# A change to a kernel

A Trainium2 kernel in raw Bass. Each change is traced through the code before it is run; then its result is given, and at the end why.

## The inputs

From the reference program:

~~~python
D_MODEL = 1024
BATCH = 1
SEQ = 512
DEPTH = 2
CHUNK = 64
N_MIXERS = 2
FOX_HEADS = 16
FOX_HEAD_DIM = D_MODEL // FOX_HEADS
FOX_Q_BLOCK = 128
FOX_IN = 3 * D_MODEL + FOX_HEADS
GLA_HEADS = 4
GLA_KEY_DIM = D_MODEL // 2
GLA_VAL_DIM = D_MODEL
GLA_DK = GLA_KEY_DIM // GLA_HEADS
GLA_DV = GLA_VAL_DIM // GLA_HEADS
GLA_GATE_RANK = 16
GLA_GATE_TAU = 16.0
GLA_IN = 2 * GLA_KEY_DIM + GLA_VAL_DIM + GLA_GATE_RANK + GLA_VAL_DIM
D_FF = 4 * D_MODEL
EPS = 1e-6
N_FOX_LAYERS = (DEPTH + 1) // 2
N_GLA_LAYERS = DEPTH // 2
kernel_name = 'fox_gla_hybrid_trunk'
_drawn_inputs = setup_inputs
def setup_inputs(seed: int = 0) -> dict:
    key = jax.random.key(seed)
    ks = jax.random.split(key, 14)
    D = D_MODEL
    nrm = jax.random.normal
    x = nrm(ks[0], (BATCH, SEQ, D), jnp.float32)
    fox_w_in = nrm(ks[1], (N_FOX_LAYERS, D, FOX_IN), jnp.float32) * D ** -0.5
    fox_b_f = jax.random.uniform(ks[2], (N_FOX_LAYERS, FOX_HEADS), jnp.float32, 0.0, 3.0)
    fox_w_out = nrm(ks[3], (N_FOX_LAYERS, D, D), jnp.float32) * D ** -0.5
    gla_w_in = nrm(ks[4], (N_GLA_LAYERS, D, GLA_IN), jnp.float32) * D ** -0.5
    gla_w_gate_up = nrm(ks[5], (N_GLA_LAYERS, GLA_GATE_RANK, GLA_KEY_DIM), jnp.float32) * GLA_GATE_RANK ** -0.5
    gla_b_gate = 0.1 * nrm(ks[6], (N_GLA_LAYERS, GLA_KEY_DIM), jnp.float32)
    gla_norm_g = 1.0 + 0.05 * nrm(ks[7], (N_GLA_LAYERS, GLA_DV), jnp.float32)
    gla_w_out = nrm(ks[8], (N_GLA_LAYERS, GLA_VAL_DIM, D), jnp.float32) * GLA_VAL_DIM ** -0.5
    mlp_w_up = nrm(ks[9], (DEPTH, D, D_FF), jnp.float32) * D ** -0.5
    mlp_w_down = nrm(ks[10], (DEPTH, D_FF, D), jnp.float32) * D_FF ** -0.5
    norm_mix_g = 1.0 + 0.05 * nrm(ks[11], (DEPTH, D), jnp.float32)
    norm_mlp_g = 1.0 + 0.05 * nrm(ks[12], (DEPTH, D), jnp.float32)
    norm_final_g = 1.0 + 0.05 * nrm(ks[13], (D,), jnp.float32)
    return {'x': x, 'fox_w_in': fox_w_in, 'fox_b_f': fox_b_f, 'fox_w_out': fox_w_out,
            'gla_w_in': gla_w_in, 'gla_w_gate_up': gla_w_gate_up, 'gla_b_gate': gla_b_gate,
            'gla_norm_g': gla_norm_g, 'gla_w_out': gla_w_out,
            'mlp_w_up': mlp_w_up, 'mlp_w_down': mlp_w_down,
            'norm_mix_g': norm_mix_g, 'norm_mlp_g': norm_mlp_g, 'norm_final_g': norm_final_g}
def setup_inputs(seed=0):
    import zlib
    import numpy as np
    out = dict(_drawn_inputs(seed))
    spreads = {}
    factors = {'gla_b_gate': 2.983, 'gla_norm_g': 3.142}
    for name, (base, spread) in spreads.items():
        noise = np.random.default_rng([zlib.crc32(name.encode()), seed]).standard_normal(out[name].shape)
        drawn = base * np.exp(spread * noise) if base else spread * noise
        out[name] = __import__('jax').numpy.asarray(drawn.astype(out[name].dtype))
    for name, factor in factors.items():
        out[name] = (out[name] * factor).astype(out[name].dtype)
    return out
~~~

## The kernel

This version passes the check below. Parts that the changes do not touch are left out, as marked.

~~~python
from contextlib import ExitStack
import concourse.bass as bass
from concourse import mybir
F32 = mybir.dt.float32
F32R = mybir.dt.float32r
BF16 = mybir.dt.bfloat16
I32 = mybir.dt.int32
U8 = mybir.dt.uint8
ALU = mybir.AluOpType
ACT = mybir.ActivationFunctionType
ds = bass.ds
P = 128
S = 512
TB = S // P
D = 1024
KT = D // P
# ... lines 17 to 23 left out
GLA_H = 4
GLA_K = D // 2
DK = GLA_K // GLA_H
DV = D // GLA_H
# ... lines 28 to 32 left out
LEVELS = 7
# ... lines 34 to 39 left out
OFF = [P * t * (t + 1) // 2 for t in range(TB)]
# ... lines 41 to 45 left out
LEVEL_BANK = (0, 1)
QK_BANK = (0, 6)
GAIN = (0, 2, 1, 3)
SLOTS = 4
UNIT = 2048
V_U = ((0, 1), (3, 4))
QK_U = (2, 5, 6, 7, 8, 9, 10, 11)
# ... lines 53 to 55 left out
GROUPS = DFF // D
WINO_UNITS = 11
U0, U1, U2, U3, W11, T1, T2, W22, T3, W21, T4 = range(WINO_UNITS)
HI_SLOT = (0, 1, 3, 1, 2, 0, 1, 2, 0, 1, 2)
STAGE = (0, 1, 2, 0, 3, 3, 3, 0, 1, 2, 3)
# ... lines 61 to 65 left out
PRODUCTS = ((W11, A_11, 4), (T1, A_R1, 6), (T2, A_S2, 4), (W22, A_S4, 6), (T3, A_S3, 4), (W21, A_12, 2), (T4, A_22, 4))
SUMS = ((0, 0, 1), (2, 1, 1), (0, 1, -1), (0, 1, 1), (2, 1, -1), (0, 0, 1), (2, 0, 1))
HB = 2 * P
GLA_U = MLP0_U + GROUPS * WINO_UNITS
GLA_OUT_U = GLA_U + 3 * GLA_H
MLP1_U = GLA_OUT_U + 4
UNITS = MLP1_U + GROUPS * WINO_UNITS
GQK_U = (GLA_U, GLA_U + 4, GLA_U + 6, GLA_U + 9)
GV_U = ((GLA_U + 1, GLA_U + 2), (GLA_U + 7, GLA_U + 8))
# ... lines 75 to 83 left out
LOADS_AFTER = {0: (6, 8, 7), 4: (9,), 6: (10,), 8: (11,), 10: (12,), 12: (13,), 14: (14,)}
MOVES = 6
# ... lines 86 to 91 stand in the diff
    return 3 + t if pair == 0 else 4 + t % 2
def goT_bank(k):
# ... lines 94 to 98 left out
def slot_of(c):
    if c < MLP0_U:
        return FOX_SLOT[c]
    return (c - GLA_U) % SLOTS
def loads_of(c):
    return 0 if c == 0 else 4 if c in QK_U else 2 if c in GQK_U else 1
# ... lines 105 to 111 stand in the diff
    slot = dict(loads)[unit]
    of_slot = [u for u, at in loads if at == slot]
    return loaded((MLP0_U, MLP1_U)[layer] - 1, slot) + of_slot.index(unit) + 1, LOADS_PER_SLOT[slot], slot
# ... lines 115 to 127 left out
        self.eng, self.sem, self.n, self.turns = eng, sem, 0, 0
    def enter(self, turn, per):
        self.turns, self.per, self.at = turn * per, per, self.n
# ... lines 131 to 137 left out
def fox_gla_trunk(nc, x, fox_w_in, fox_b_f, fox_w_out, gla_w_in, gla_w_gate_up, gla_b_gate,
# ... lines 139 to 144 left out
    gla_in_d = gla_w_in.rearrange("a (k p) n -> (a p) k n", p=P)
    gla_out_d = gla_w_out.rearrange("a (k p) n -> (a p) k n", p=P)
    up_d = mlp_w_up.rearrange("a (k p) n -> a p k n", p=P)
# ... lines 148 to 155 stand in the diff
        gate_w = sb("gate_w", [P, 2, KT, RANK])
        gain = sb("gain", [P, 4, KT])
        ss = sb("ss", [P, 2, TB])
        rstd = sb("rstd", [P, TB])
# ... lines 160 to 165 left out
        w_stage = sb("w_stage", [P, SLOTS, UNIT])
        w_hi = sb("w_hi", [P, SLOTS, UNIT], F32R)
        w_lo = sb("w_lo", [P, SLOTS, UNIT], F32R)
# ... lines 169 to 198 left out
        with ExitStack() as mem:
            u_raw = sb("u_raw", [P, 2, 8 * HB], at=mem)
            u_hi3 = sb("u_hi3", [P, 3, 7 * HB], F32R, mem)
            u_lo3 = sb("u_lo3", [P, 3, 7 * HB], F32R, mem)
            ge = sb("ge", [P, P], at=mem)
        with ExitStack() as mem:
# ... lines 205 to 211 stand in the diff
            kl = sb("kl", [P, 2, S], at=mem)
            restart = sb("restart", [P, TB, P], BF16, mem)
            pair_lo = sb("pair_lo", [P, S], F32R, mem)
            ones_r = sb("ones_r", [P, P], F32R, mem)
            pair_hi = gates_split[:].rearrange("p k n -> p (k n)")
            with ExitStack() as gates:
                zT = sb("zT", [P, S], F32R, gates)
                gup = sb("gup", [P, GLA_K], F32R, gates)
                only = sb("only", [P, TB, P], at=gates)
# ... lines 221 to 228 stand in the diff
        gate_w_loaded, bf_loaded = sem("gate_w_loaded"), sem("bf_loaded")
        gup_loaded, gn_loaded, fgain_loaded = sem("gup_loaded"), sem("gn_loaded"), sem("fgain_loaded")
        out_stored, fgain_scaled = sem("out_stored"), sem("fgain_scaled")
        w_loaded = [sem(f"w_loaded{s}") for s in range(SLOTS)]
# ... lines 233 to 235 left out
        w_hi_made, w_lo_made, w_begun = sem("w_hi_made"), sem("w_lo_made"), sem("w_begun")
# ... lines 237 to 272 left out
        gv_done, gv_copied, r_done, tanh_made, silu_made = (
            sem("gv_done"), sem("gv_copied"), sem("r_done"), sem("tanh_made"), sem("silu_made"))
        half_diff, diff_made, decay_made, ql_made, level_done, level_kept, orstd_made = (
            sem("half_diff"), sem("diff_made"), sem("decay_made"), sem("ql_made"), sem("level_done"),
            sem("level_kept"), sem("orstd_made"))
        since_exp, qsince_made, tail_diff, tail_exp, ktail_made, tail_turned, tailT_made = (
# ... lines 279 to 284 stand in the diff
        def fp(ap):
            return ap.bitcast(F32)
        def flat(ap):
            return ap.rearrange("p c n -> p (c n)")
        probs, pT_hi, pT_lo = w_stage[:, 3, 0:TRI], w_hi[:, 3, 0:TRI], w_lo[:, 3, 0:TRI]
        vo_by_head = vo[:].rearrange("p i (j f d) -> p i j f d", j=TB, f=4)
        def v_part(half, j, lo):
            part = vo_by_head[:, 1 + 4 * half:5 + 4 * half, j, :, :]
# ... lines 293 to 300 left out
        def u_parts(lo, j, first, last):
            three, slot = ((u_hi3, w_hi), (u_lo3, w_lo))[lo]
            return three[:, j, first * HB:last * HB] if j < 3 else slot[:, 3, first * HB:last * HB]
        def raw_parts(j, first, last):
# ... lines 305 to 310 stand in the diff
            return ap.rearrange("p (c n) -> p c n", c=TB)
        def halves(ap, half):
# ... lines 313 to 316 left out
        def cols(buf, slot, c, first=0):
            return buf[:, slot, first:first + KT * c].rearrange("p (k n) -> p k n", k=KT)
# ... lines 319 to 325 left out
        def _(sp):
            def load(i, per, c, dst, src):
                if c < MLP0_U:
# ... lines 329 to 343 stand in the diff
                    if j == 3:
                        sp.wait_ge(probs_turned, 3 * FOX_H)
                    load(0, 0, c, *rows_of(fox_out_d, (j % 2) * (KT // 2), (j // 2) * S, slot_of(c)))
                elif c in QK_U:
                    pair = QK_U.index(c)
                    to = w_stage[:, slot_of(c), :].rearrange("p (k a two d) -> p k a two d", k=KT, a=2, two=2)
                    if c in HEIR_OF:
                        sp.wait_ge(w_lo_made, HEIR_OF[c] + 1)
# ... lines 352 to 388 left out
            for t in range(TB):
                sp.dma_start(h[:, t, :], x_d[t]).then_inc(x_loaded[t], 16)
# ... lines 391 to 398 left out
                    load_fox(c)
            load_fox(FOX_OUT_U + 3)
# ... lines 401 to 416 stand in the diff
                sp.wait_ge(y_right, t + 1)
                sp.wait_ge(y_left, t + 1)
                sp.dma_start(out_d[t], hn[:, t, :]).then_inc(out_stored, 16)
            sp.wait_ge(y_left, TB)
            sp.dma_start(out_d[TB - 1][:, 0:S], hn[:, TB - 1, 0:S]).then_inc(out_stored, 16)
            sp.wait_ge(out_stored, 16 * (TB + 1))
        @block.gpsimd
        def _(pool):
# ... lines 425 to 489 left out
            for a in range(GLA_H):
# ... lines 491 to 496 left out
                for j in range(2):
# ... lines 498 to 500 left out
                    pool.tensor_tensor(orstd[:, two], orstd[:, two], half_rstd[:, two], ALU.mult).then_inc(orstd_made, 1)
# ... lines 502 to 504 left out
        def _(act):
            mine = Steps(act, act_step)
            for j, g in enumerate((norm_mix_g, norm_mlp_g)):
                act.dma_start(gain_rows[16 * j:16 * j + 16, :],
                              g.rearrange("l (k p) -> (l k) p", p=P)).then_inc(gain_loaded, 16)
# ... lines 510 to 517 stand in the diff
                    late = 1 if c in (GLA_U, GLA_U + 1, GLA_U + 2) else 0
# ... lines 519 to 525 stand in the diff
                if unit in (T1, T2, T3, T4):
                    act.wait_ge(t_made, g * 4 + (layer * 4 * GROUPS + (T1, T3, T2, T4).index(unit) + 1))
                else:
                    count, per, slot = wino_loaded(layer, unit)
                    act.wait_ge(w_loaded[slot], g * (16 * per) + 16 * count)
                act.activation(w_hi[:, HI_SLOT[unit], :], w_stage[:, STAGE[unit], :], ACT.Copy).then_inc(w_hi_made, 1)
            def first_up_hi(layer):
                c = (MLP0_U, MLP1_U)[layer]
                act.wait_ge(w_loaded[0], 16 * wino_loaded(layer, U0)[0])
                act.wait_ge(w_begun, c + LEFT_FOR[U0] + 1)
                act.activation(w_hi[:, 0, :], w_stage[:, 0, :], ACT.Copy).then_inc(w_hi_made, 1)
            def split_hi_half(c, half):
                slot = slot_of(c)
                part = slice(half * UNIT // 2, (half + 1) * UNIT // 2)
# ... lines 540 to 549 left out
            def first_hi(k):
                act.wait_ge(first_loaded[k], 16)
                part = slice(k * S, (k + 1) * S)
                act.activation(w_hi[:, 0, part], w_stage[:, 0, part],
                               ACT.Copy).then_inc(first_hi_made if k < KT // 2 - 1 else w_hi_made, 1)
            def last_square(half, t):
                act.wait_ge(added, ADDS - WINO_ADDS + (7 if half else 11) + t)
                part = slice(half * S, (half + 1) * S)
# ... lines 558 to 572 left out
            def late_squares(n, adds, half):
                for t in range(TB):
# ... lines 575 to 578 left out
                    part = slice(half * S, (half + 1) * S)
# ... lines 580 to 594 left out
            def mlp(layer, c):
# ... lines 596 to 637 left out
                with act.Fori(0, GROUPS - 1) as g:
                    wino(g)
                    count, per, slot = wino_loaded(layer, U0)
# ... lines 641 to 681 left out
            def keep_v(half):
                for j, b in enumerate(V_BANKS[half]):
                    act.wait_ge(v_done, half * TB + j + 1)
                    act.activation(v_part(half, j, 0), bank[b][:].rearrange("p (i a d) -> p i a d", i=4, a=2),
                                   ACT.Copy).then_inc(v_hi_made, 1)
# ... lines 687 to 693 left out
            def exps(h):
                for m, (t, b, first) in enumerate(SCORES):
                    act.wait_ge(least_made, h * TB + (m + 1 if m < 2 else TB))
                    w = (t + 1) * P
                    part = probs[:, OFF[t]:OFF[t] + w]
                    act.activation(part, part, ACT.Exp, scale=-1.0, bias=least[:, t:t + 1],
                                   accum_out=rsum[:, t:t + 1]).then_inc(exp_made, 1)
            def normalise(h):
                act.wait_ge(rinv_made, h + 1)
                for t in (1, 0):
                    part = probs[:, OFF[t]:OFF[t] + (t + 1) * P]
# ... lines 705 to 772 left out
            def keep_v(pair, t):
                act.wait_ge(gv_done, pair * TB + t + 1)
                act.wait_ge(grstd_made, 1)
                if pair:
                    act.wait_ge(go_done, 4)
                act.activation(gv[:, t, :], bank[gv_bank(pair, t)][:], ACT.Copy,
                               scale=rstd[:, t:t + 1]).then_inc(gv_copied, 1)
            def decays(a, lv):
                act.wait_ge(diff_made, a * LEVELS + lv)
                act.activation(decay[:, lv % 2, :], decay[:, lv % 2, :], ACT.Exp, scale=1.0 / TAU).then_inc(decay_made, 1)
            def decays_last(a):
                act.wait_ge(diff_made, (a + 1) * LEVELS)
                act.activation(decay[:, LEVELS % 2, 0:S // 2], decay[:, LEVELS % 2, 0:S // 2], ACT.Exp,
                               scale=1.0 / TAU).then_inc(decay_made, 1)
            def keep_pair(a, lv):
                act.wait_ge(pair_made, 2 * a + (lv > 0) + 1)
                if a == 0 and lv == 0:
# ... lines 790 to 797 stand in the diff
                    act.wait_ge(go_made, a * TB)
                for t in ts:
                    act.wait_ge(r_done, a * 2 + t // 2 + 1)
                    act.activation(silu_of(a)[:, t, :], bank[4 + t // 2][:, t % 2 * DV:(t % 2 + 1) * DV], ACT.Tanh,
                                   scale=half_rstd[:, t:t + 1]).then_inc(tanh_made, 1)
            def turn_tail(a):
                act.wait_ge(tail_turned, a + 1)
                act.activation(flat(tailT[:]), bank[2][:, 0:(TB - 1) * P], ACT.Copy).then_inc(tailT_made, 1)
# ... lines 806 to 817 left out
            def squares(a):
                for c in range(TB):
                    if c % 2 == 0:
                        act.wait_ge(go_done, a * 2 + (c // 2 + 1))
# ... lines 822 to 825 left out
            keep_v(0, 0)
            keep_v(0, 1)
            decays(0, 1)
            exps_since(0)
# ... lines 830 to 849 stand in the diff
            decays(1, 2)
            decays(1, 3)
            decays(1, 4)
            split_hi(0, 0, c + 7)
            tanhs(1)
            decays(1, 5)
            decays(1, 6)
            turn_tail(1)
# ... lines 858 to 871 stand in the diff
            decays(2, 4)
            keep_v(1, 3)
            decays(2, 5)
            decays(2, 6)
            turn_tail(2)
# ... lines 877 to 899 stand in the diff
            decays(3, 6)
            keep_goT(4)
# ... lines 902 to 907 stand in the diff
            keep_goT(6)
            keep_goT(7)
            out_slots(1, GLA_OUT_U)
# ... lines 911 to 914 left out
        def _(pe):
# ... lines 916 to 1130 left out
            def project_qk(h, ks):
# ... lines 1132 to 1144 left out
                for k in ks:
                    mm = pe.matmul(to, hi[:, k, h % 2, :], hT_lo[:, k, :], start=(k == 0), stop=False)
# ... lines 1147 to 1149 left out
                    mm = pe.matmul(to, lo[:, k, h % 2, :], hT_hi[:, k, :], start=False, stop=(k == KT - 1))
                if ks[-1] == KT - 1:
                    mm.then_inc(qk_done, 1)
            def scores(h):
# ... lines 1154 to 1157 left out
                for m, (t, bk, first) in enumerate(SCORES):
# ... lines 1159 to 1161 left out
                    a = pe.matmul(to, qb[0:FOX_HD + 2, par, mine], kb[0:FOX_HD + 2, par, 0:w], start=False, stop=True,
                                  skip_group_check=True)
# ... lines 1164 to 1175 left out
            def values(h):
# ... lines 1177 to 1183 left out
                for part in (pT_hi, pT_lo):
                    for j, at in enumerate((0, 512, 1024, 896)):
                        mm = pe.matmul(bank[1][:, j * P:], vo[:, 1 + h // 2, (2 * j + h % 2) * P:(2 * j + h % 2 + 1) * P],
# ... lines 1187 to 1240 left out
            def project_gqk(a, part, ks, before=None):
                first = QK_BANK[0] if a == 0 else QK_BANK[1]
                w = [x[:, :, part * DK:(part + 1) * DK] for x in unit(0, 0, GQK_U[a], 2 * DK)]
# ... lines 1244 to 1250 stand in the diff
                for k in ks:
                    if before:
                        before(k)
                    mm = pe.matmul(to, w[0][:, k, :], hT_lo[:, k, :], start=(k == (ks[0] if before else 0)), stop=False)
                    if k == (ks[0] if before else 0) and part == 0:
                        mm.then_inc(w_begun, 1)
                    pe.matmul(to, w[0][:, k, :], hT_hi[:, k, :], start=False, stop=False)
                    mm = pe.matmul(to, w[1][:, k, :], hT_hi[:, k, :], start=False, stop=(k == (ks[-1] if before else KT - 1)))
                if before or ks[-1] == KT - 1:
                    mm.then_inc((gq_done, gk_done)[part], 1)
            def project_gv(pair, t, kg):
# ... lines 1262 to 1264 left out
                if kg == 0:
                    if pair == 0 and t:
                        pe.wait_ge(g_abs, t)
                        pe.wait_ge(g_min, t)
                    elif pair == 0:
                        pe.wait_ge(z_scaled, 1)
# ... lines 1271 to 1284 stand in the diff
                                     range(KT), True, True, t == 0)
                if t % 2:
                    mm.then_inc(r_done, 1)
            def level(a, lv):
# ... lines 1289 to 1302 left out
                if a * (LEVELS + 1) + lv > 1:
                    pe.wait_ge(level_kept, a * (LEVELS + 1) + (lv - 1))
                for t in range(TB):
                    mm = pe.matmul(bank[LEVEL_BANK[lv % 2]][0:rows, t * w:(t + 1) * w], ks[:, t * P:t * P + rows],
                                   qs[:, t * w:(t + 1) * w], start=True, stop=True)
                mm.then_inc(level_done, 1)
            def turn_tail(a):
                pe.wait_ge(ktail_made, a + 1)
                if a:
                    pe.wait_ge(go_made, a * TB)
                for c in range(TB - 1):
# ... lines 1314 to 1336 stand in the diff
                if k < OUT_EARLY:
                    if k < 2:
                        pe.wait_ge(gk_copied, GLA_H)
                        pe.wait_ge(go_made, 3 * TB)
                    elif k < 4:
                        pe.wait_ge(silu_made, 2 * GLA_H + k - 3)
                    else:
                        pe.wait_ge(goT_lo_made, k - 3)
                else:
                    pe.wait_ge(go_made, GLA_H * TB)
                    pe.wait_ge(level_kept, GLA_H * (LEVELS + 1))
                for t in range(TB):
                    mm = pe.transpose(bank[goT_bank(k)][:, t * P:(t + 1) * P], o_all[:, t, k * P:(k + 1) * P], ident[:])
# ... lines 1350 to 1365 left out
            for t in range(TB):
                mm = pe.matmul(bank[2][:, t * P:(t + 1) * P], root[:], only[:, t, :], start=True, stop=True)
# ... lines 1368 to 1478 left out
            add_rows(0, 0, GLA_OUT_U, hT, lambda kg: pe.wait_ge(goT_lo_made, 4 * kg + 4), False,
# ... lines 1480 to 1483 left out
        def _(dve):
            mine = Steps(dve, dve_step)
# ... lines 1486 to 1492 stand in the diff
                dve.wait_ge(w_hi_made, g * WINO_UNITS + (c + unit + 1))
                unit %= WINO_UNITS
                to, at = HI_SLOT[unit], STAGE[unit]
                dve.tensor_tensor(w_lo[:, to, :], w_stage[:, at, :], fp(w_hi[:, to, :]), ALU.subtract).then_inc(w_lo_made, 1)
            def wino_sum(layer, g, unit):
# ... lines 1498 to 1500 left out
                if need is not None:
                    count, per, slot = wino_loaded(layer, need)
# ... lines 1503 to 1508 left out
            def split_lo_half(c, half):
                slot = slot_of(c)
                part = slice(half * UNIT // 2, (half + 1) * UNIT // 2)
# ... lines 1512 to 1517 left out
            def first_norm(t, half):
                dve.wait_ge(rstd_made, t + 1)
                part = slice(half * S, (half + 1) * S)
# ... lines 1521 to 1543 left out
            def first_lo(k):
# ... lines 1545 to 1548 left out
                part = slice(k * S, (k + 1) * S)
# ... lines 1550 to 1685 left out
            def keep_v(half):
                for j, b in enumerate(V_BANKS[half]):
                    dve.wait_ge(v_hi_made, half * TB + j + 1)
                    dve.tensor_tensor(v_part(half, j, 1), bank[b][:].rearrange("p (i a d) -> p i a d", i=4, a=2),
                                      fp(v_part(half, j, 0)), ALU.subtract).then_inc(v_lo_made, 1)
# ... lines 1691 to 1703 left out
            def normalise(h):
# ... lines 1705 to 1707 left out
                for t in (3, 2):
                    part = probs[:, OFF[t]:OFF[t] + (t + 1) * P]
# ... lines 1710 to 1785 left out
            def gates(a):
                dve.wait_ge(g_min, a + 1)
                dve.wait_ge(g_ln, min(a, 1) + 1)
                mine.then(dve.tensor_tensor(gb[:, a, :], gb[:, a, :], glog[:, a, :], ALU.subtract))
                dve.wait_ge(gla_filled, 4)
                dve.tensor_tensor_scan(gb[:, a, :], flat(restart[:]), gb[:, a, :], 0.0, ALU.mult, ALU.add).then_inc(gb_made, 1)
            def differences(a, lv):
                half = P >> lv
                if lv > 2 or a:
                    dve.wait_ge(ql_made, a * SCALINGS + 2 * max(lv - 2, 0))
                if lv == 2 or lv == 1 and a:
                    dve.wait_ge(pair_lo_made, 2 * a + lv - 1)
                dve.wait_ge(gb_made, a + 1)
                left, right = halves(gb[:, a, :], half)
                to_left, to_right = halves(decay[:, lv % 2, :], half)
                middle = left[:, :, half - 1:half].to_broadcast([P, S // (2 * half), half])
                dve.tensor_tensor(to_left, middle, left, ALU.subtract).then_inc(half_diff, 1)
                dve.tensor_tensor(to_right, right, middle, ALU.subtract).then_inc(diff_made, 1)
            def last_differences(a):
# ... lines 1805 to 1807 left out
                dve.tensor_tensor(to, right, left, ALU.subtract).then_inc(diff_made, 1)
            def last_decayed(a):
                dve.wait_ge(decay_made, (a + 1) * LEVELS)
                e, to = (decay[:, LEVELS % 2, j * S // 2:(j + 1) * S // 2].rearrange("p (n s) -> p n s", s=1)
                         for j in range(2))
                dve.tensor_tensor(to, halves(gk[:], 1)[0], e, ALU.mult).then_inc(ql_made, 1)
                dve.wait_ge(ql_made, (a + 1) * SCALINGS)
                dve.tensor_tensor(to, halves(gq[:], 1)[1], to, ALU.mult).then_inc(pair_made, 1)
            def pairs(a):
                dve.wait_ge(gk_copied, a + 1)
                if a:
                    dve.wait_ge(ql_made, a * SCALINGS)
                dve.tensor_tensor(decay[:, 0, :], gq[:], gk[:], ALU.mult).then_inc(pair_made, 1)
            def pairs_lo(a, lv):
                dve.wait_ge(pair_hi_made, 2 * a + (lv > 0) + 1)
                first, w = (S // 2, S // 2) if lv else (0, S)
                dve.tensor_tensor(pair_lo[:, 0:w], decay[:, lv % 2, first:first + w], fp(pair_hi[:, 0:w]),
                                  ALU.subtract).then_inc(pair_lo_made, 1)
# ... lines 1826 to 1831 stand in the diff
                dve.tensor_tensor(halves(kl[:, lv % 2, :], half)[0], halves(gk[:], half)[0], dl,
                                  ALU.mult).then_inc(ql_made, 1)
            def keep(a, lv):
                dve.wait_ge(level_done, a * (LEVELS + 1) + (lv + 1))
                if lv == 0:
                    got = by_block(bank[LEVEL_BANK[0]][:])
                    dve.tensor_tensor(attnT, got, ident[:].unsqueeze(1).to_broadcast([P, TB, P]),
                                      ALU.mult).then_inc(level_kept, 1)
                else:
                    dve.wait_ge(level_kept, a * (LEVELS + 1) + lv)
                    half = P >> lv
                    dve.memset(turn, 0.0)
                    rows = KEYS[lv]
                    dve.copy_predicated(right_halves(attnT[0:rows], half), right_halves(
                        masks[0:rows, lv - 1, :].unsqueeze(1).to_broadcast([rows, TB, P]), half),
                        bank[LEVEL_BANK[lv % 2]][0:rows, 0:S // 2].rearrange("p (c n s) -> p c n s", c=TB, s=half)).then_inc(
                            level_kept, 1)
            def tail_differences(a):
                b3 = by_block(gb[:, a, :])[:, 0:TB - 1, :]
                dve.tensor_tensor(tail[:], b3[:, :, P - 1:P].to_broadcast([P, TB - 1, P]), b3,
                                  ALU.subtract).then_inc(tail_diff, 1)
# ... lines 1853 to 1858 stand in the diff
                    to = silu_of(a)[:, 2 * j:2 * j + 2, :]
                    dve.scalar_tensor_tensor(out=to, in0=to, scalar=1.0,
                                             in1=bank[4 + j][:].rearrange("p (t n) -> p t n", t=2), op0=ALU.add,
                                             op1=ALU.mult).then_inc(silu_made, 1)
            def states(a):
                dve.wait_ge(kv_done, a + 1)
                dve.tensor_copy(state[:, 0, :], bank[2][:, 0:DV]).then_inc(state_made, 1)
                for c in range(1, TB - 1):
                    dve.wait_ge(through_made, a + 1)
                    dve.wait_ge(state_made, a * (TB - 1) + c)
# ... lines 1869 to 1890 left out
            split_lo(0, 0, GR_U[0])
            gates(0)
            differences(0, 1)
            tail_differences(0)
# ... lines 1895 to 1916 stand in the diff
            decayed(0, 6)
            last_differences(0)
            split_lo(0, 0, c + 5)
            keep(0, 5)
            last_decayed(0)
# ... lines 1922 to 1930 stand in the diff
            tail_differences(1)
# ... lines 1932 to 1937 stand in the diff
            decayed(1, 2)
            differences(1, 3)
            differences(1, 4)
            keep(1, 1)
            decayed(1, 3)
            keep(1, 2)
            decayed(1, 4)
            differences(1, 5)
# ... lines 1946 to 1951 stand in the diff
            decayed(1, 6)
            last_differences(1)
            split_lo(0, 0, c + 8)
            keep(1, 5)
            last_decayed(1)
# ... lines 1957 to 1983 stand in the diff
            decayed(2, 6)
            last_differences(2)
            split_lo(0, 0, c + 10)
            keep(2, 5)
            last_decayed(2)
# ... lines 1989 to 2008 stand in the diff
            keep(3, 1)
            decayed(3, 3)
            keep(3, 2)
# ... lines 2012 to 2017 stand in the diff
            keep_goT(1)
            keep_goT(2)
            keep_goT(3)
            differences(3, 6)
# ... lines 2022 to 2026 left out
            keep(3, 5)
            last_decayed(3)
# ... lines 2029 to 2036 stand in the diff
            keep_goT(7)
            add_slots(GLA_OUT_U, GLA_ADDS, 3, 1)
# ... lines 2039 to 2054 left out
    for i, (shape, dtype) in enumerate(_OUTS):
# ... lines 2056 to 2061 left out
~~~

## The check

Each version is built for the chip and then run in the instruction-level simulator with its race detector on. The run must end, and the outputs must be finite and agree with the reference within bounds. A version can fail by a data race, a semaphore race, a deadlock, NaN or inf, wrong values, a read of memory that it has not written, or a refusal by the build. The simulator fills memory that was never written with NaN and refuses most reads of bytes that still belong to an earlier tile.

## Change 1, to the kernel above

~~~diff
--- before.py
+++ after.py
@@ -86,6 +86,8 @@
 RUN_UP = 40
 LAST_WHOLE = FOX_H - 4
 HALVED = (7, 8, 9, 10, 11, 12, 13, 14)
+def stage_of(c):
+    return (c - GLA_U) % (SLOTS - 1) if GLA_U <= c < GLA_OUT_U + 3 else slot_of(c)
 def qk_bank(head):
     return 1 if head == 2 else 0
 def gv_bank(pair, t):
@@ -105,7 +107,7 @@
 def plain(c):
     return c < MLP0_U or GLA_U <= c < MLP1_U
 def loaded(c, slot):
-    earlier = sum(loads_of(u) for u in range(c + 1) if plain(u) and slot_of(u) == slot)
+    earlier = sum(loads_of(u) for u in range(c + 1) if plain(u) and stage_of(u) == slot)
     return earlier + (c >= GLA_U) * GROUPS * LOADS_PER_SLOT[slot]
 def wino_loaded(layer, unit):
     loads = [(u, slot) for u, slot, _ in WINO_LOADS]
@@ -148,8 +150,13 @@
     down_d = mlp_w_down.rearrange("a (k p) n -> a p k n", p=P)
     down_pairs_d = mlp_w_down.rearrange("a (k two p) n -> a p k two n", two=2, p=P)
     with ExitStack() as ctx:
+        ends = {}
         def sb(name, shape, dt=F32, at=ctx):
-            return at.enter_context(nc.sbuf_tensor(name, shape, dt))
+            tile = at.enter_context(nc.sbuf_tensor(name, shape, dt))
+            ends[name] = nc.sbuf_base
+            return tile
+        def over(name, shape, last, count):
+            return nc.alloc_sbuf_tensor_at(name, shape, F32R, offset=ends[last] - 4 * count)
         def sem(name):
             return ctx.enter_context(nc.semaphore(name))
         ident = sb("ident", [P, P])
@@ -205,7 +212,7 @@
             o_all = sb("o_all", [P, TB, D], at=mem)
             gq = sb("gq", [P, S], at=mem)
             gk = sb("gk", [P, S], at=mem)
-            gv = sb("gv", [P, TB, 2 * DV], at=mem)
+            gv = sb("gv", [P, TB, 2 * DV], F32R, mem)
             gb = sb("gb", [P, GLA_H, S], at=mem)
             decay = sb("decay", [P, 2, S], at=mem)
             ql = sb("ql", [P, 2, S // 2], at=mem)
@@ -221,8 +228,14 @@
                 root = sb("root", [P, P], at=gates)
             tail = sb("tail", [P, TB - 1, P], at=mem)
             since = sb("since", [P, TB, P], at=mem)
-            tailT = sb("tailT", [P, TB - 1, P], at=mem)
+            tailT = sb("tailT", [P, TB - 1, P], F32R, mem)
             state = sb("state", [P, TB - 1, DV], at=mem)
+        gv_lo = over("gv_lo", [P, TB, 2 * DV], "w_stage", UNIT)
+        tailT_lo = over("tailT_lo", [P, TB - 1, P], "tail", (TB - 1) * P)
+        since_lo = over("since_lo", [P, TB - 1, P], "since", (TB - 1) * P)
+        state_lo = over("state_lo", [P, TB - 1, DV], "state", (TB - 1) * DV)
+        since_hi = over("since_hi", [P, TB - 1, P], "ql", S)
+        state_hi = over("state_hi", [P, TB - 1, DV], "kl", 2 * S)
         bank = [ctx.enter_context(nc.psum_tensor(f"bank{i}", [P, S], F32)) for i in range(8)]
         x_loaded = [sem(f"x_loaded{t}") for t in range(TB)]
         gain_loaded, gain_turned, gain_made = sem("gain_loaded"), sem("gain_turned"), sem("gain_made")
@@ -279,6 +292,10 @@
             sem("since_exp"), sem("qsince_made"), sem("tail_diff"), sem("tail_exp"), sem("ktail_made"),
             sem("tail_turned"), sem("tailT_made"))
         kv_done, state_made, through_made = sem("kv_done"), sem("state_made"), sem("through_made")
+        gv_lo_made, tailT_lo_made, since_hi_made, since_lo_made = (
+            sem("gv_lo_made"), sem("tailT_lo_made"), sem("since_hi_made"), sem("since_lo_made"))
+        state_hi_made, state_lo_made, attn_hi_made, attn_lo_made = (
+            sem("state_hi_made"), sem("state_lo_made"), sem("attn_hi_made"), sem("attn_lo_made"))
         go_done, go_squared, go_made = sem("go_done"), sem("go_squared"), sem("go_made")
         go_turned, goT_hi_made, goT_lo_made = sem("go_turned"), sem("goT_hi_made"), sem("goT_lo_made")
         block = ctx.enter_context(nc.Block())
@@ -305,6 +322,7 @@
             return u_raw[:, j % 2, first * HB:last * HB]
         glog, rstd_wide, attnT = o_all[:, :, 0:S], o_all[:, :, 3 * DV:3 * DV + P], o_all[:, :, 3 * DV + P:D]
         gup_raw, z_raw = gk, gq[0:GATE_ROWS, :]
+        attn_hi, attn_lo = (ap[:, 0:S].rearrange("p (c n) -> p c n", c=TB) for ap in (pair_hi, pair_lo))
         def silu_of(a):
             return o_all[:, :, 2 * DV:3 * DV] if a < 2 else gb[:, 0:2, :].rearrange("p a (t n) -> p (a t) n", t=2)
         def by_block(ap):
@@ -329,15 +347,17 @@
                     if c in HEIR_OF:
                         sp.wait_ge(w_lo_made, HEIR_OF[c] + 1)
                 else:
-                    late = 1 if c in (GLA_U, GLA_U + 2) else 0
+                    late = 1 if c in (GLA_U, GLA_U + 2) or c >= GLA_U + SLOTS - 1 else 0
                     sp.wait_ge(w_lo_made, c - SLOTS + 1 + late)
-                sp.dma_start(dst, src).then_inc(w_loaded[slot_of(c)], 16)
+                    if c == GLA_OUT_U + 3:
+                        sp.wait_ge(go_done, 2 * GLA_H)
+                sp.dma_start(dst, src).then_inc(w_loaded[stage_of(c)], 16)
             def rows_of(src, row, first, slot):
                 return (w_stage[:, slot, :].rearrange("p (k n) -> p k n", k=KT // 2),
                         src[:, ds(row, KT // 2), first:first + S])
             def load_rows(i, per, c, src, row):
                 for j in range(4):
-                    load(i, per, c + j, *rows_of(src, row + (j % 2) * (KT // 2), (j // 2) * S, slot_of(c + j)))
+                    load(i, per, c + j, *rows_of(src, row + (j % 2) * (KT // 2), (j // 2) * S, stage_of(c + j)))
             def load_fox(c):
                 if c >= FOX_OUT_U:
                     j = c - FOX_OUT_U
@@ -401,16 +421,16 @@
             load_mlp(0, MLP0_U)
             for c in range(GLA_U, GLA_OUT_U):
                 if c in GQK_U:
-                    a, to = GQK_U.index(c), cols(w_stage, slot_of(c), 2 * DK)
+                    a, to = GQK_U.index(c), cols(w_stage, stage_of(c), 2 * DK)
                     load(0, 0, c, to[:, :, 0:DK], gla_in_d[:, :, a * DK:(a + 1) * DK])
                     sp.dma_start(to[:, :, DK:2 * DK], gla_in_d[:, :, GLA_K + a * DK:GLA_K + (a + 1) * DK]).then_inc(
-                        w_loaded[slot_of(c)], 16)
+                        w_loaded[stage_of(c)], 16)
                 elif c in GR_U:
                     first = 2 * GLA_K + D + RANK + GR_U.index(c) * DV
-                    load(0, 0, c, cols(w_stage, slot_of(c), DV), gla_in_d[:, :, first:first + DV])
+                    load(0, 0, c, cols(w_stage, stage_of(c), DV), gla_in_d[:, :, first:first + DV])
                 else:
                     pair = 0 if c in GV_U[0] else 1
-                    load(0, 0, c, *rows_of(gla_in_d, GV_U[pair].index(c) * (KT // 2), 2 * GLA_K + pair * S, slot_of(c)))
+                    load(0, 0, c, *rows_of(gla_in_d, GV_U[pair].index(c) * (KT // 2), 2 * GLA_K + pair * S, stage_of(c)))
             load_rows(0, 0, GLA_OUT_U, gla_out_d, 0)
             load_mlp(1, MLP1_U)
             for t in range(TB - 1):
@@ -510,8 +530,8 @@
             act.wait_ge(ident_made, 1)
             act.activation(warm, ident[:, 0:1], ACT.Square).then_inc(warmed, 1)
             def split_hi(i, per, c):
-                slot = slot_of(c)
-                act.wait_ge(w_loaded[slot], loaded(c, slot) * 16)
+                slot, stage = slot_of(c), stage_of(c)
+                act.wait_ge(w_loaded[stage], loaded(c, stage) * 16)
                 if c in LEFT_BY:
                     act.wait_ge(w_begun, LEFT_BY[c] + 1)
                 elif c >= MLP0_U:
@@ -519,7 +539,7 @@
                     act.wait_ge(w_begun, c - SLOTS + 2 + late)
                 if c == FOX_OUT_U + 3:
                     act.wait_ge(o_done, FOX_H)
-                act.activation(w_hi[:, slot, :], w_stage[:, slot, :], ACT.Copy).then_inc(w_hi_made, 1)
+                act.activation(w_hi[:, slot, :], w_stage[:, stage, :], ACT.Copy).then_inc(w_hi_made, 1)
             def wino_hi(layer, g, unit):
                 c = (MLP0_U, MLP1_U)[layer]
                 act.wait_ge(w_begun, g * WINO_UNITS + (c + LEFT_FOR[unit] + 1))
@@ -790,8 +810,21 @@
                     act.wait_ge(z_done, 1)
                 if a or lv:
                     act.wait_ge(level_done, a * (LEVELS + 1) + (lv > 0))
+                if a and lv == 0:
+                    act.wait_ge(go_done, 2 * a)
                 first, w = (S // 2, S // 2) if lv else (0, S)
                 act.activation(pair_hi[:, 0:w], decay[:, lv % 2, first:first + w], ACT.Copy).then_inc(pair_hi_made, 1)
+            def since_rounded(a):
+                act.wait_ge(qsince_made, a + 1)
+                act.wait_ge(level_done, a * (LEVELS + 1) + LEVELS)
+                act.activation(since_hi[:], since[:, 1:TB, :], ACT.Copy).then_inc(since_hi_made, 1)
+            def state_rounded(a):
+                act.wait_ge(state_made, (a + 1) * (TB - 1))
+                act.wait_ge(level_done, a * (LEVELS + 1) + LEVELS)
+                act.activation(state_hi[:], state[:], ACT.Copy).then_inc(state_hi_made, 1)
+            def attn_rounded(a):
+                act.wait_ge(level_kept, (a + 1) * (LEVELS + 1))
+                act.activation(attn_hi, attnT, ACT.Copy).then_inc(attn_hi_made, 1)
             def tanhs(a, ts=range(TB)):
                 act.wait_ge(grstd_made, 1)
                 if a % 2:
@@ -830,20 +863,23 @@
             tail_decay(0)
             keep_v(0, 2)
             decays(0, 2)
+            split_hi(0, 0, c + 4)
             decays(0, 3)
             decays(0, 4)
             keep_v(0, 3)
-            split_hi(0, 0, c + 4)
             decays(0, 5)
             decays(0, 6)
             turn_tail(0)
             split_hi(0, 0, c + 5)
             decays_last(0)
             keep_pair(0, 7)
-            split_hi(0, 0, c + 6)
+            since_rounded(0)
+            state_rounded(0)
             tanhs(0)
+            attn_rounded(0)
             keep_pair(1, 0)
             squares(0)
+            split_hi(0, 0, c + 6)
             decays(1, 1)
             exps_since(1)
             tail_decay(1)
@@ -858,14 +894,17 @@
             split_hi(0, 0, c + 8)
             decays_last(1)
             keep_pair(1, 7)
-            split_hi(0, 0, c + 9)
+            since_rounded(1)
+            state_rounded(1)
+            attn_rounded(1)
             keep_pair(2, 0)
+            keep_v(1, 0)
             squares(1)
-            keep_v(1, 0)
             keep_v(1, 1)
             decays(2, 1)
             exps_since(2)
             tail_decay(2)
+            split_hi(0, 0, c + 9)
             decays(2, 2)
             keep_v(1, 2)
             decays(2, 3)
@@ -877,23 +916,26 @@
             split_hi(0, 0, c + 10)
             decays_last(2)
             keep_pair(2, 7)
+            since_rounded(2)
+            state_rounded(2)
             split_hi(0, 0, c + 11)
+            attn_rounded(2)
             keep_pair(3, 0)
-            decays(3, 1)
-            split_hi(0, 0, c + 12)
             tanhs(2, (0, 1))
             squares(2)
+            decays(3, 1)
             tanhs(2, (2, 3))
             exps_since(3)
             tail_decay(3)
+            split_hi(0, 0, c + 12)
             decays(3, 2)
             decays(3, 3)
             decays(3, 4)
             tanhs(3, (0, 1))
             decays(3, 5)
             tanhs(3, (2, 3))
+            turn_tail(3)
             keep_goT(0)
-            turn_tail(3)
             keep_goT(1)
             keep_goT(2)
             keep_goT(3)
@@ -902,6 +944,9 @@
             keep_goT(5)
             decays_last(3)
             keep_pair(3, 7)
+            since_rounded(3)
+            state_rounded(3)
+            attn_rounded(3)
             split_hi(0, 0, c + 13)
             split_hi(0, 0, c + 14)
             squares(3)
@@ -1244,7 +1289,7 @@
                 if (before or ks[0] == 0) and part == 0:
                     split_of(0, 0, GQK_U[a])
                     if a == 1:
-                        pe.wait_ge(gv_copied, TB)
+                        pe.wait_ge(gv_lo_made, TB)
                     elif a:
                         pe.wait_ge(gk_copied, a)
                 to = bank[first + part][:]
@@ -1271,14 +1316,14 @@
                     elif t < 2:
                         pe.wait_ge(silu_made, 2 + t + 1)
                     else:
-                        pe.wait_ge(gv_copied, TB + t - 1)
+                        pe.wait_ge(gv_lo_made, TB + t - 1)
                 mm = block_of_tokens(bank[b][:], t, unit(0, 0, c), hT, range(4 * kg, 4 * kg + 4), kg == 0, kg == 1, t == 0)
                 if kg:
                     mm.then_inc(gv_done, 1)
             def project_gr(a, t):
                 if t == 0:
                     split_of(0, 0, GR_U[a])
-                    pe.wait_ge(gv_copied, 3 if a < 2 else 2 * TB)
+                    pe.wait_ge(gv_lo_made, 3 if a < 2 else 2 * TB)
                 if a and t % 2 == 0:
                     pe.wait_ge(silu_made, a * 2 - 1 + t // 2)
                 mm = block_of_tokens(bank[4 + t // 2][:, (t % 2) * DV:(t % 2 + 1) * DV], t, unit(0, 0, GR_U[a], DV), hT,
@@ -1314,23 +1359,32 @@
                     mm = pe.transpose(bank[2][:, c * P:(c + 1) * P], tail[:, c, :], ident[:])
                 mm.then_inc(tail_turned, 1)
             def outer(a):
-                pe.wait_ge(tailT_made, a + 1)
-                pe.wait_ge(gv_copied, TB if a < 2 else 2 * TB)
+                pe.wait_ge(tailT_lo_made, a + 1)
+                pe.wait_ge(gv_lo_made, TB if a < 2 else 2 * TB)
+                part = slice(a % 2 * DV, (a % 2 + 1) * DV)
                 for c in range(TB - 1):
-                    mm = pe.matmul(bank[2 + c // 2][:, (c % 2) * DV:(c % 2 + 1) * DV], tailT[:, c, :],
-                                   gv[:, c, a % 2 * DV:(a % 2 + 1) * DV], start=True, stop=True)
+                    to = bank[2 + c // 2][:, (c % 2) * DV:(c % 2 + 1) * DV]
+                    pe.matmul(to, tailT[:, c, :], gv_lo[:, c, part], start=True, stop=False)
+                    pe.matmul(to, tailT[:, c, :], gv[:, c, part], start=False, stop=False)
+                    mm = pe.matmul(to, tailT_lo[:, c, :], gv[:, c, part], start=False, stop=True)
                 mm.then_inc(kv_done, 1)
             def attend(a):
-                pe.wait_ge(qsince_made, a + 1)
+                part = slice(a % 2 * DV, (a % 2 + 1) * DV)
                 to = [bank[2 + c // 2][:, (c % 2) * DV:(c % 2 + 1) * DV] for c in range(TB)]
+                pe.wait_ge(since_lo_made, a + 1)
+                pe.wait_ge(state_lo_made, a + 1)
                 for c in range(1, TB):
-                    pe.wait_ge(state_made, a * (TB - 1) + min(c + 1, TB - 1))
-                    pe.matmul(to[c], since[:, c, :], state[:, c - 1, :], start=(c < 3), stop=False,
+                    pe.matmul(to[c], since_hi[:, c - 1, :], state_lo[:, c - 1, :], start=(c < 3), stop=False,
                               skip_group_check=True)
-                pe.wait_ge(level_kept, (a + 1) * (LEVELS + 1))
+                    pe.matmul(to[c], since_hi[:, c - 1, :], state_hi[:, c - 1, :], start=False, stop=False,
+                              skip_group_check=True)
+                    pe.matmul(to[c], since_lo[:, c - 1, :], state_hi[:, c - 1, :], start=False, stop=False,
+                              skip_group_check=True)
+                pe.wait_ge(attn_lo_made, a + 1)
                 for c in range(TB):
-                    mm = pe.matmul(to[c], attnT[:, c, :], gv[:, c, a % 2 * DV:(a % 2 + 1) * DV], start=False, stop=True,
-                                   skip_group_check=True)
+                    pe.matmul(to[c], attn_hi[:, c, :], gv_lo[:, c, part], start=False, stop=False, skip_group_check=True)
+                    pe.matmul(to[c], attn_hi[:, c, :], gv[:, c, part], start=False, stop=False, skip_group_check=True)
+                    mm = pe.matmul(to[c], attn_lo[:, c, :], gv[:, c, part], start=False, stop=True, skip_group_check=True)
                     if c % 2:
                         mm.then_inc(go_done, 1)
             def turn_go(k):
@@ -1486,7 +1540,7 @@
             def split_lo(i, per, c):
                 slot = slot_of(c)
                 dve.wait_ge(w_hi_made, i * per + (c + 1))
-                dve.tensor_tensor(w_lo[:, slot, :], w_stage[:, slot, :], fp(w_hi[:, slot, :]),
+                dve.tensor_tensor(w_lo[:, slot, :], w_stage[:, stage_of(c), :], fp(w_hi[:, slot, :]),
                                   ALU.subtract).then_inc(w_lo_made, 1)
             def wino_lo(layer, g, unit):
                 c = (MLP0_U, MLP1_U)[layer]
@@ -1826,6 +1880,8 @@
             def decayed(a, lv):
                 half = P >> lv
                 dve.wait_ge(decay_made, a * LEVELS + lv)
+                if a and lv == 1:
+                    dve.wait_ge(go_done, 2 * a)
                 dl, dr = halves(decay[:, lv % 2, :], half)
                 dve.tensor_tensor(ql[:, lv % 2, :].rearrange("p (n s) -> p n s", s=half), halves(gq[:], half)[1], dr,
                                   ALU.mult).then_inc(ql_made, 1)
@@ -1853,6 +1909,23 @@
             def keep_through(a):
                 dve.wait_ge(since_exp, a + 1)
                 dve.tensor_copy(through[:].unsqueeze(2), since[:, :, P - 1:P]).then_inc(through_made, 1)
+            def v_residual(pair, t):
+                dve.wait_ge(gv_copied, pair * TB + t + 1)
+                dve.scalar_tensor_tensor(out=gv_lo[:, t, :], in0=bank[gv_bank(pair, t)][:], scalar=rstd[:, t:t + 1],
+                                         in1=fp(gv[:, t, :]), op0=ALU.mult, op1=ALU.subtract).then_inc(gv_lo_made, 1)
+            def tail_residual(a):
+                dve.wait_ge(tailT_made, a + 1)
+                dve.tensor_tensor(flat(tailT_lo[:]), bank[2][:, 0:(TB - 1) * P], fp(flat(tailT[:])),
+                                  ALU.subtract).then_inc(tailT_lo_made, 1)
+            def since_residual(a):
+                dve.wait_ge(since_hi_made, a + 1)
+                dve.tensor_tensor(since_lo[:], since[:, 1:TB, :], fp(since_hi[:]), ALU.subtract).then_inc(since_lo_made, 1)
+            def state_residual(a):
+                dve.wait_ge(state_hi_made, a + 1)
+                dve.tensor_tensor(state_lo[:], state[:], fp(state_hi[:]), ALU.subtract).then_inc(state_lo_made, 1)
+            def attn_residual(a):
+                dve.wait_ge(attn_hi_made, a + 1)
+                dve.tensor_tensor(attn_lo, attnT, fp(attn_hi), ALU.subtract).then_inc(attn_lo_made, 1)
             def silus(a):
                 for j in range(2):
                     dve.wait_ge(tanh_made, a * TB + 2 * j + 2)
@@ -1895,22 +1968,27 @@
             pairs_lo(0, 0)
             differences(0, 2)
             dve.wait_ge(levels_zeroed, 1)
+            v_residual(0, 0)
             decayed(0, 1)
             keep(0, 0)
             keep_through(0)
+            v_residual(0, 1)
             decayed(0, 2)
             differences(0, 3)
             differences(0, 4)
+            v_residual(0, 2)
             gates(1)
             gates(2)
-            gates(3)
+            split_lo(0, 0, c + 4)
             keep(0, 1)
             decayed(0, 3)
             keep(0, 2)
             decayed(0, 4)
             differences(0, 5)
             differences(0, 6)
-            split_lo(0, 0, c + 4)
+            v_residual(0, 3)
+            gates(3)
+            tail_residual(0)
             keep(0, 3)
             decayed(0, 5)
             keep(0, 4)
@@ -1922,9 +2000,11 @@
             states(0)
             pairs_lo(0, 7)
             keep(0, 6)
-            split_lo(0, 0, c + 6)
+            since_residual(0)
+            state_residual(0)
             silus(0)
             keep(0, 7)
+            attn_residual(0)
             keep_qk(1)
             pairs(1)
             differences(1, 1)
@@ -1932,6 +2012,7 @@
             pairs_lo(1, 0)
             decayed(1, 1)
             differences(1, 2)
+            split_lo(0, 0, c + 6)
             outputs(0)
             keep(1, 0)
             keep_through(1)
@@ -1946,6 +2027,7 @@
             differences(1, 6)
             silus(1)
             split_lo(0, 0, c + 7)
+            tail_residual(1)
             keep(1, 3)
             decayed(1, 5)
             keep(1, 4)
@@ -1957,27 +2039,35 @@
             states(1)
             pairs_lo(1, 7)
             keep(1, 6)
+            since_residual(1)
+            state_residual(1)
+            keep(1, 7)
+            attn_residual(1)
             keep_qk(2)
             pairs(2)
-            keep(1, 7)
             differences(2, 1)
             tail_differences(2)
             pairs_lo(2, 0)
+            v_residual(1, 0)
+            differences(2, 2)
+            v_residual(1, 1)
             decayed(2, 1)
-            differences(2, 2)
-            split_lo(0, 0, c + 9)
             outputs(1)
             keep(2, 0)
             keep_through(2)
+            split_lo(0, 0, c + 9)
             decayed(2, 2)
             differences(2, 3)
             differences(2, 4)
+            v_residual(1, 2)
             keep(2, 1)
             decayed(2, 3)
             keep(2, 2)
             decayed(2, 4)
             differences(2, 5)
             differences(2, 6)
+            v_residual(1, 3)
+            tail_residual(2)
             keep(2, 3)
             decayed(2, 5)
             keep(2, 4)
@@ -1989,20 +2079,23 @@
             states(2)
             pairs_lo(2, 7)
             keep(2, 6)
+            since_residual(2)
+            state_residual(2)
+            keep(2, 7)
+            attn_residual(2)
             keep_qk(3)
+            pairs(3)
             split_lo(0, 0, c + 11)
-            pairs(3)
-            keep(2, 7)
+            pairs_lo(3, 0)
             differences(3, 1)
             tail_differences(3)
-            pairs_lo(3, 0)
             decayed(3, 1)
             differences(3, 2)
-            split_lo(0, 0, c + 12)
             silus(2)
             outputs(2)
             keep(3, 0)
             keep_through(3)
+            split_lo(0, 0, c + 12)
             decayed(3, 2)
             differences(3, 3)
             differences(3, 4)
@@ -2012,6 +2105,7 @@
             decayed(3, 4)
             differences(3, 5)
             silus(3)
+            tail_residual(3)
             keep(3, 3)
             decayed(3, 5)
             keep_goT(0)
@@ -2029,8 +2123,11 @@
             pairs_lo(3, 7)
             states(3)
             keep(3, 6)
+            since_residual(3)
+            state_residual(3)
+            keep(3, 7)
+            attn_residual(3)
             split_lo(0, 0, c + 13)
-            keep(3, 7)
             split_lo(0, 0, c + 14)
             outputs(3)
             keep_goT(6)
~~~

### Trace

1. The hunks, in order.
- `stage_of(c)`: GLA units up to `GLA_OUT_U + 2` stage in `w_stage` slots 0 to 2; `loaded` counts by stage.
- `sb` records `ends`; `over` places F32R aliases.
- `gv`, `tailT` become F32R. Aliases: `gv_lo` in `w_stage`, `tailT_lo` in `tail`, `since_lo` in `since`, `state_lo` in `state`, `since_hi` in `ql`, `state_hi` in `kl`.
- Eight new semaphores; `attn_hi`, `attn_lo` are views of `pair_hi`, `pair_lo`.
- SP: `late` widened, `go_done` wait for `GLA_OUT_U + 3`, loads go to `stage_of`.
- ACT: `split_hi` reads the stage; `keep_pair` waits on `go_done`; three `*_rounded` steps; new order.
- PE: four `gv_copied` waits become `gv_lo_made`; `outer` and `attend` use three matmuls per product.
- DVE: `split_lo` reads the stage; `decayed` waits on `go_done`; five `*_residual` steps; new order.

2. Alias addresses, taking `ends` as each tile's end. `gv_lo` is 4 × 512 = 2048 floats = `UNIT`, so `w_stage` slot 3. `tailT_lo` (384) covers `tail`; `since_lo` (384) covers `since[:, 1:4]`; `state_lo` (768) covers `state`. `since_hi` starts at the beginning of `ql` (512 floats, 384 used), `state_hi` at that of `kl` (1024, 768 used). All fit and add no space. `tail` is allocated after the `gates` stack closes; its alias uses its own end. F32R outputs from ACT and DVE feed matmuls whose two operands are both F32R. Each `scalar_tensor_tensor` or `tensor_tensor` takes at most one PSUM input, as the Trainium skill's page "PSUM — Partial Sum Buffer" requires.

3. Staging, with c = `GLA_U` + n. Stage is n % 3 for n ≤ 14 and 3 for n = 15. For n ≥ 3 the load waits `w_lo_made` ≥ c − 2, which is `split_lo` of unit c − 3, the previous reader of that stage. For n = 15 it waits `go_done` ≥ 8, after the last `attend` read of `gv_lo`. Is slot 3 free at `v_residual(0, 0)`? Its last MLP reader is `wino_lo` on DVE and `wino_hi` on ACT, before `keep_v(0, 0)`, whose `gv_copied` the residual waits on. n = 0 and n = 2 keep their waits; n = 1 keeps stage 1. `loaded` for MLP1 counts the same mapping as the increments.

4. `split_hi(c + 4)` moved earlier needs the load of n = 4, hence `split_lo` of n = 1, and `w_begun` ≥ c + 2; `keep_v(0, 2)` precedes it, so n = 1 and n = 2 have begun. `split_hi(c + 6)` needs `w_begun` from n = 3, which exceeds nothing yet unmet after `tanhs(0)`. No cycle shows in the printed lines; the PE order (lines 1368 to 1478) is left out.

5. `gv_lo` rewrite. `v_residual(1, t)` waits `gv_copied` ≥ 5 + t; `keep_v(1, t)` waited `go_done` ≥ 4, so `attend(1)` has finished reading. PE overwrites the gv banks only after `gv_lo_made`: pair 1, t = 2 waits 5, which frees bank 4 from t = 0; t = 3 waits 6 for bank 5. `project_gr` waits 3 (banks 4, 5 from t = 1, 2); `project_gqk` a = 1 waits 4 (bank 6).

6. Bank 3 for pair 0, t = 0: next written by `outer(0)`, behind `gv_lo_made` ≥ 4. Bank 2: `tail_residual` reads it after `tailT_made`, and `outer` overwrites after `tailT_lo_made`. `tailT_lo` overwrites `tail`, which PE's transposes read; `tailT_made` follows `tail_turned`, so that is ordered. `tail_differences(1)` rewrites `tail` while `outer(0)` read `tailT_lo`: `states(0)` waited `kv_done` ≥ 1 earlier on DVE.

7. `attend` lost its `state_made` waits, which protected banks 2 and 3 from overwrite during `states`. `state_lo_made` follows `state_hi_made`, which follows `state_made` ≥ 3(a + 1); the chain carries it. Flags: c = 1 starts bank 2, c = 2 starts bank 3, c = 3 and c = 0 find cleared bits, overwrite once, then accumulate.

8. `since_hi` over `ql`, `state_hi` over `kl`. ACT writes after `level_done` ≥ 8a + 7, so levels 1 to 6 have read them. Level 7 takes `pair_hi`/`pair_lo` by `keep_pair(a, 7)`; its operand lines (1289 to 1302) are left out. The next writer, `decayed(a + 1, 1)`, waits `go_done` ≥ 2(a + 1); later `decayed` calls follow it on DVE.

9. `attn_hi` over `pair_hi`: `attn_rounded` waits `level_kept` ≥ 8(a + 1), after level 7. `keep_pair(a, 0)` waits `go_done` ≥ 2a before rewriting. `pairs_lo(a, 0)` rewrites `pair_lo` after `pair_hi_made`, inheriting that wait. `keep(a + 1, 0)` rewrites `attnT` after `level_done`, which needs `pair_lo_made`, after `attn_residual(a)` and `attn_lo_made` through `go_done`.

10. `since_lo` over `since`. `attend(a)` reads it; the next writer is `exps_since(a + 1)` on ACT, whose body is left out. Order on ACT: `keep_pair(1, 0)` waits `go_done` ≥ 2 before `exps_since(1)`; likewise `keep_pair(2, 0)` and `keep_pair(3, 0)`. Does `keep_through(a)` still read `since` when `since_residual` writes it? Both are DVE; `states(a)` waits `through_made` between them.

11. `state_lo` over `state`. `states(a + 1)` rewrites `state[:, 0]` after `kv_done` ≥ a + 2, and DVE has passed `decayed(a + 1, 1)` with its `go_done` wait. `state_residual` writes in place after ACT's read, through `state_hi_made`.

12. Reordering on DVE for cycles. Head 2: `differences(2, 2)` waits `pair_lo_made` ≥ 5 (just issued) and `ql_made` ≥ 2·`SCALINGS`; it now precedes `decayed(2, 1)` and writes `decay[:, 0]`, a different half from level 1. `v_residual(1, 0)` needs `keep_v(1, 0)`, which on ACT precedes `decays(2, 1)`; `keep_v(1, 1)` follows `squares(1)`, needing only `go_done` 4. `gv_done` 5 needs `silu_made` 3, given by `silus(1)` earlier. Head 3: `pairs_lo(3, 0)` precedes `differences(3, 1)`, which waits `pair_lo_made` ≥ 6. ACT `tanhs(2, (0, 1))` now precedes `decays(3, 1)`; `r_done` 5 needs `split_lo(c + 11)`, issued before `decayed(3, 1)`, and `gv_lo_made` 8. `tanhs(2, (2, 3))` needs `silu_made` 4, already met. Whether PE places `project_gr(2, ·)` behind `level(3, 1)` lies in the left-out lines.

13. `split_hi(c + 11)` sits before `attn_rounded(2)`: its load needs `split_lo(c + 8)`, done, and `split_hi` itself needs `w_begun` from n = 8, done before `gv_done` 5. `split_hi(c + 13)` needs `w_begun` from n = 10, begun by `project_gr(2, 0)`. `gates(3)` now follows `v_residual(0, 3)` and reads `glog` in `o_all[:, :, 0:S]` before `outputs(0)`, whose order on DVE is kept.

14. Weighing. Every alias has a writer under its own name before its first read, and each reuse traced closes on a printed wait. The simulator refuses reads of bytes belonging to an earlier tile: `tail`, `since`, `state`, `ql`, `kl` are rewritten under their own names each head, and `kl`'s right halves, zeroed once (`levels_zeroed`), are the open point. `decayed` writes only `halves(kl)[0]`, while `level` reads `ks[:, t * P:t * P + rows]` contiguously, including right halves that `state_hi` now holds from head 0 on. Those key rows are masked off by `copy_predicated`, so values survive, but `level(1, 1)` reads bytes last written as `state_hi`. That read occurs on every schedule and ranks first; the forecast is a refused read of another tile's data.

Verdict before the run: it reads memory that it has not written, or goes out of bounds (chance of passing: 30 in 100).

### Result

The version read memory that it had not written, or went out of bounds.

~~~text
RuntimeError: Attempt to read data for sbuf tensor kl (id: 54) accessed memory that's potentially conflicting with
  - state_hi_54 (line 159, 
~~~

## Trying a fix

Step 14 found this fault: the message, cut after `line 159,`, names `kl` and `state_hi`. `state_hi` leaves its bytes in right halves that `decayed` never writes. `kl` must be filled again under its own name, after `go_done` ≥ 2a and before `decayed(a, 1)` writes its left halves.

~~~diff
--- before.py
+++ after.py
@@ -1883,4 +1883,5 @@
                 if a and lv == 1:
                     dve.wait_ge(go_done, 2 * a)
+                    mine.then(dve.memset(kl[:], 0.0))
                 dl, dr = halves(decay[:, lv % 2, :], half)
                 dve.tensor_tensor(ql[:, lv % 2, :].rearrange("p (n s) -> p n s", s=half), halves(gq[:], half)[1], dr,
~~~

The memset covers both halves of `kl`, so levels 1 to 6 of heads 1 to 3 read bytes last written as `kl`. `go_done` puts it after the reads of `state_hi`, and the earlier levels are done by then. `mine.then`, used the same way in `gates`, likely waits, which orders the left-half writes behind it. No space is added. The risk is a second fault that this early stop hid, in the reordered steps or the left-out lines. Chance of passing: 77 in 100.

The patched version passed the check.

The run confirms that refilling `kl` removes the refused read; it does not name the level (not run on a chip). The patch keeps every alias. It likely only quiets the check: if the masked `copy_predicated` drops the rows fed by those columns, the outputs are the same without the refill. The masks are built in left-out lines. "`decayed` never writes" is too strong: `decayed(a, 3)` writes parts of level 1's right halves, but later. That `mine.then` waits was a guess; the `ql` product needs no such wait.

## Why change 1 failed

The check sets the rule: most reads of bytes last written under another tile's name are refused. Before the change no printed line laid another tile over `kl` while it was in use, so its unwritten columns stayed its own. Likely only the checker objects: a stale key column reaches only its own output row, and the masked `copy_predicated` must already drop the rows fed by earlier levels' leftovers.

The trace in hindsight. Step 14 decided it. Step 8 had closed that alias on ordering alone.

Step 12 is false in "`r_done` 5 needs `split_lo(c + 11)`". The GLA units outside `GQK_U` and `GV_U` are +3, +5, +10 and +11, so head 2's is c + 10, as step 13 itself says (`GR_U` is not printed).

Step 14 rested on left-out lines for `ks` being `kl`, for "zeroed once", and for naming `level(1, 1)`. The message confirms `kl` but not the level; if `KEYS[1]` is 64, level 1 reads no right half and level 2 is the first to do so. Steps 4, 8, 9, 10 and 12 also leaned on left-out lines. The patched version keeps those orders and all the aliases, adding only the refill of `kl`, which settles them for the simulator.

To carry over. When a change aliases a new tile onto an existing buffer, check that the old name rewrites every byte that it later reads. A buffer that is only partly rewritten on each trip and is read in wider runs fails this, even when all the waits hold.
